# A change to a kernel

A Trainium2 kernel in raw Bass. Each change is traced through the code before it is run; then its result is given, and at the end why.

## The inputs

From the reference program:

~~~python
D_MODEL = 1024
BATCH = 1
SEQ = 1024
DEPTH = 1
MEM_LEN = 256
MIX_WIDTH = D_MODEL
FOX_HEADS = 8
FOX_HEAD_DIM = (MIX_WIDTH // 2) // FOX_HEADS
FOX_WIDTH = FOX_HEADS * FOX_HEAD_DIM
GDN_HEADS = 4
GDN_HEAD_DIM = (MIX_WIDTH // 2) // GDN_HEADS
GDN_WIDTH = GDN_HEADS * GDN_HEAD_DIM
CONV_WIDTH = 4
GDN_CHUNK = 64
Q_BLOCK = 128
XATTN_HEADS = 4
XATTN_HEAD_DIM = 128
XATTN_WIDTH = XATTN_HEADS * XATTN_HEAD_DIM
D_FF = 4 * D_MODEL
EPS = 1e-6
NEG_INF = -1e30
IN_SIZES = [3 * FOX_WIDTH, FOX_HEADS, 3 * GDN_WIDTH, GDN_HEADS, GDN_HEADS, GDN_WIDTH]
IN_DIM = sum(IN_SIZES)
IN_OFFSETS = [int(o) for o in np.cumsum(IN_SIZES)[:-1]]
kernel_name = "hymba_fox_gdn_memxattn_block"
_drawn_inputs = setup_inputs
def setup_inputs(seed: int = 0) -> dict:
    key = jax.random.key(seed)
    ks = jax.random.split(key, 26)
    L = DEPTH
    f32 = jnp.float32
    def nrm(k, shape, scale):
        return jax.random.normal(k, shape, f32) * scale
    def gain(k, dim):
        return 1.0 + 0.02 * jax.random.normal(k, (L, dim), f32)
    dt = jnp.exp(jax.random.uniform(ks[10], (L, GDN_HEADS), f32,
                                    minval=np.log(0.001), maxval=np.log(0.1)))
    return {
        "x": nrm(ks[0], (BATCH, SEQ, D_MODEL), 1.0),
        "mem": nrm(ks[1], (BATCH, MEM_LEN, D_MODEL), 1.0),
        "norm_mix_g": gain(ks[2], D_MODEL),
        "w_in": nrm(ks[3], (L, D_MODEL, IN_DIM), D_MODEL ** -0.5),
        "fox_qnorm_g": gain(ks[4], FOX_HEAD_DIM),
        "fox_knorm_g": gain(ks[5], FOX_HEAD_DIM),
        "fox_f_bias": 2.0 + 0.5 * jax.random.normal(ks[6], (L, FOX_HEADS), f32),
        "fox_onorm_g": gain(ks[7], FOX_HEAD_DIM),
        "gdn_conv_w": nrm(ks[8], (L, CONV_WIDTH, 3 * GDN_WIDTH), CONV_WIDTH ** -0.5),
        "gdn_A_log": jnp.log(jax.random.uniform(ks[9], (L, GDN_HEADS), f32, minval=1.0, maxval=16.0)),
        "gdn_dt_bias": dt + jnp.log(-jnp.expm1(-dt)),
        "gdn_onorm_g": gain(ks[11], GDN_HEAD_DIM),
        "w_out": nrm(ks[12], (L, MIX_WIDTH, D_MODEL), MIX_WIDTH ** -0.5),
        "norm_xattn_g": gain(ks[13], D_MODEL),
        "mem_norm_g": gain(ks[14], D_MODEL),
        "w_cq": nrm(ks[15], (L, D_MODEL, XATTN_WIDTH), D_MODEL ** -0.5),
        "w_ckv": nrm(ks[16], (L, D_MODEL, 2 * XATTN_WIDTH), D_MODEL ** -0.5),
        "xattn_qnorm_g": gain(ks[17], XATTN_HEAD_DIM),
        "xattn_knorm_g": gain(ks[18], XATTN_HEAD_DIM),
        "w_co": nrm(ks[19], (L, XATTN_WIDTH, D_MODEL), XATTN_WIDTH ** -0.5),
        "norm_mlp_g": gain(ks[20], D_MODEL),
        "w_mlp1": nrm(ks[21], (L, D_MODEL, D_FF), D_MODEL ** -0.5),
        "w_mlp2": nrm(ks[22], (L, D_FF, D_MODEL), D_FF ** -0.5),
    }
def setup_inputs(seed=0):
    import zlib
    import numpy as np
    out = dict(_drawn_inputs(seed))
    spreads = {}
    factors = {'fox_qnorm_g': 6.38,
     'fox_knorm_g': 5.479,
     'fox_onorm_g': 4.646,
     'gdn_onorm_g': 7.529,
     'norm_xattn_g': 8.0,
     'mem_norm_g': 8.0,
     'xattn_qnorm_g': 8.0,
     'xattn_knorm_g': 8.0,
     'norm_mlp_g': 10.775}
    for name, (base, spread) in spreads.items():
        noise = np.random.default_rng([zlib.crc32(name.encode()), seed]).standard_normal(out[name].shape)
        drawn = base * np.exp(spread * noise) if base else spread * noise
        out[name] = __import__('jax').numpy.asarray(drawn.astype(out[name].dtype))
    for name, factor in factors.items():
        out[name] = (out[name] * factor).astype(out[name].dtype)
    return out
~~~

## The kernel

This version passes the check below. Parts that the changes do not touch are left out, as marked.

~~~python
import math
from contextlib import ExitStack
import concourse.bass as bass
from concourse import mybir
F32 = mybir.dt.float32
F32R = mybir.dt.float32r
BF16 = mybir.dt.bfloat16
ALU = mybir.AluOpType
ACT = mybir.ActivationFunctionType
AX = mybir.AxisListType
P = 128
D = 1024
S = 1024
KT = D // P
NT = S // P
HALF = 512
FH, FD = 8, 64
GH, GD = 4, 128
XH, XD = 4, 128
# ... lines 20 to 23 left out
ONE = 1
# ... lines 25 to 28 left out
CONV = 4
LEVELS = 7
GK, GQ, GV, FQ, FK, FV, GZ = range(7)
STEP_TILES = 7
# ... lines 33 to 36 left out
T_OUT = T_MIX + STEPS * STEP_TILES
# ... lines 38 to 43 left out
PHASES = [(T_MIX, STEPS, STEP_TILES), (T_OUT, (T_MLP - T_OUT) // 4, 4),
# ... lines 45 to 48 left out
V_MIX, V_XAT, V_MEM, V_MLP = 0, 8, 16, 24
V_CONV = 32
V_GON, V_XQ, V_XK = 80, 81, 82
V_BIAS = 83
V_ALOG = 99
# ... lines 54 to 75 stand in the diff
        prep += [(name, h) for h in range(2)]
    for l in range(1, LEVELS):
        for name in ("lt", "tlt", "tt"):
            prep += [(name, h, l) for h in range(2)]
    for name in ("w", "u"):
        prep += [(name, h) for h in range(2)]
    for h in range(2):
        for c in range(4):
            scan += [("read", h, c), ("write", h, c)]
# ... lines 85 to 90 stand in the diff
            out.append(fill[at][0])
            due += fill[at][2]
            at += 1
    out += [p for p, _, _ in fill[at:]]
    return out + [("gdn_norm",)]
SCHEDULE = mixer_schedule()
TURNS = {}
for _u in range(2 * NT):
# ... lines 99 to 101 left out
def build_layer(nc, xt, memt, wstream, wgate, consts, vecs, out):
    with ExitStack() as ctx:
        def sb(name, shape, dt=F32, c=ctx):
            return c.enter_context(nc.sbuf_tensor(name, shape, dt))
        def sem(name):
            return ctx.enter_context(nc.semaphore(name))
# ... lines 108 to 110 left out
        h_hi = sb("h_hi", [P, KT, S], F32R)
        h_lo = sb("h_lo", [P, KT, S], F32R)
        x = sb("x", [P, KT, S])
# ... lines 114 to 120 left out
        mix = ExitStack()
        msb = lambda name, shape, dt=F32: sb(name, shape, dt, mix)
        xf = x[:, :, :].rearrange("p k s -> p (k s)")
        gk, gq, gv, gz = (xf[:, S * n:S * (n + 1)] for n in range(4))
# ... lines 125 to 130 stand in the diff
        kb_tok = halves(msb("kb_tok", [P, S]))
        n_tok = halves(msb("n_tok", [P, S]))
        tmT_both = halves(msb("tmT", [P, S]))
        qe_tok, tmT = tmT_both, chunks(tmT_both)
# ... lines 135 to 141 stand in the diff
        g_sc = msb("g_sc", [P, 6, NT])
        f_in = msb("f_in", [P, S])
        qk_tok = msb("qk_tok", [P, 2, NT, 2, QA])
        qkT = msb("qkT", [QA, 2, 2, S])
        v_tok = msb("v_tok", [P, NT, 2, FD + 1])
        probs = msb("probs", [P, 2, S])
        probsT = msb("probsT", [P, 4, HALF])
        o_tok = msb("o_tok", [P, NT, 2, FD])
        f_ss = msb("f_ss", [P, NT * 2])
        f_ln = msb("f_ln", [P, NT * 2])
        f_r = msb("f_r", [P, NT * 2])
        nmax = msb("nmax", [P, 2])
        rl = msb("rl", [P, 2])
        gain_q = msb("gain_q", [P, FD])
        gate_w = msb("gate_w", [P, KT, GATES])
        gate_hi = msb("gate_hi", [P, KT, GATES], F32R)
        gate_lo = msb("gate_lo", [P, KT, GATES], F32R)
        gates_tok = msb("gates_tok", [P, NT, GATES])
        ga = msb("ga", [P, NT, GATES])
        gb = msb("gb", [P, NT, GATES])
        glog = msb("glog", [P, NT, FH + GH])
        cum = msb("cum", [P, NT, FH + GH])
        tot = msb("tot", [P, NT, FH + GH])
        carry = msb("carry", [P, NT, FH])
        cumf = msb("cumf", [P, 2, STEPS, NT, 2])
        a_exp = msb("a_exp", [P, GH])
        gsc = msb("gsc", [P, 6, GH, NT])
        conv_taps = msb("conv_taps", [P, 3, CONV])
# ... lines 170 to 176 left out
        tmp = tsb("tmp", [P, 2, S])
# ... lines 178 to 188 left out
        mixed = nc.dram_tensor("mixed", (KT, P, S), F32, kind="Internal").ap()
# ... lines 190 to 194 left out
        w_split = sem("w_split")
        w_used = sem("w_used")
# ... lines 197 to 199 left out
        gained = sem("gained")
        n_sq, n_sum, n_ps, n_ln, n_rms, n_h, n_hi, n_lo = (
            sem(f"norm_{s}") for s in ("sq", "sum", "ps", "ln", "rms", "h", "hi", "lo"))
        gate_ps, gate_rows, gate_turned, gate_dve, gate_act, cum_ps, cum_read = (
# ... lines 204 to 211 stand in the diff
            sem(s) for s in ("f_sq", "f_ssd", "f_lnd", "f_rd", "qk_scaled", "q_gained", "qk_cum", "v_copied"))
        qkT_turned, qkT_copied = sem("qkT_turned"), sem("qkT_copied")
        scores_ready, max_ready, probs_ready, turned, o_done, rl_ready, o_read = (
            sem(s) for s in ("scores_ready", "max_ready", "probs_ready", "turned", "o_done", "rl_ready", "o_read"))
        probT_by = [sem("probT_act"), sem("probT_dve")]
        o_sq, o_ss, o_ln, o_r, o_scaled, o_normed, o_turned, o_staged = (
            sem(s) for s in ("o_sq", "o_ss", "o_ln", "o_r", "o_scaled", "o_normed", "o_turned", "o_staged"))
        stored_f, stored_g = sem("stored_f"), sem("stored_g")
        g_full = {6: sem("g_full6"), 7: sem("g_full7")}
        g_empty = {6: sem("g_empty6"), 7: sem("g_empty7")}
# ... lines 222 to 232 left out
        xq_squared, xq_sums, xq_ln, xq_rms, xq_ready, xs_ready, xmax_ready, xe_ready, xr_ready = (
            sem(s) for s in ("xq_squared", "xq_sums", "xq_ln", "xq_rms", "xq_ready", "xs_ready", "xmax_ready",
                             "xe_ready", "xr_ready"))
        xp_ready, xp_turned, xpT_act, xpT_dve, xo_done, xo_hi, xo_lo, co_even, w2_even = (
            sem(s) for s in ("xp_ready", "xp_turned", "xpT_act", "xpT_dve", "xo_done", "xo_hi", "xo_lo", "co_even",
# ... lines 238 to 243 left out
        for piece in SCHEDULE:
# ... lines 245 to 278 left out
        def copy_turned(eng, copy, i, u, g):
# ... lines 280 to 282 left out
            before = next((v for (v, w), d in TURNS.items() if d == c - 4), -1)
            eng.wait_ge(o_done, ONE + i * 16 + before + 1)
            copy(probsT[:, c % 4, 0:width], ps[:, 4 + c % 2, 0:width]).then_inc(probT_by[c % 2], 1)
        def norm_act(act, q, n, src, src_ready, gain, hi, lo, acc, scratch, bank):
# ... lines 287 to 292 left out
            for b in range(0, n, HALF):
                w = min(HALF, n - b)
                op = nc.scalar.activation(acc[:, b:b + w], ps[:, bank + b // HALF, 0:w], ACT.Ln, bias=eps_t[:, :],
                                          scale=1.0 / D)
# ... lines 297 to 346 left out
        def tail_tensor(pe, split_product):
# ... lines 348 to 358 left out
            with pe.Fori(0, OUT_TILES // 4) as it:
                for j in range(4):
                    pe.wait_ge(w_split, ONE + it * 4 + T_OUT + j + 1)
                    pe.wait_ge(tail_read, it * 4 + j + 1)
                    op = product(stream_slot(1, j), 0, range(KT), j, h_hi, h_lo,
                                 before=(lambda k: pe.wait_ge(mixed_lo, k + 1)) if j == 0 else None)
# ... lines 365 to 367 left out
            for hd in range(XH):
# ... lines 369 to 371 left out
                product(stream_slot(1, hd), 0, range(KT), hd, hm_hi, hm_lo, MEM,
                        before=(lambda k: pe.wait_ge(n_lo, KT + k + 1)) if hd == 0 else None).then_inc(w_used, 1)
# ... lines 374 to 391 left out
            with pe.Fori(0, XH // 2) as it:
                for j in range(2):
                    pe.wait_ge(w_split, ONE + it * 2 + T_CQ + j + 1)
                    pe.wait_ge(xq_ready, ONE + it * 2)
                    product(stream_slot(1, j), 0, range(KT), j, h_hi, h_lo,
                            before=(lambda k: pe.wait_ge(n_lo, 2 * KT + k + 1)) if j == 0 else None).then_inc(w_used, 1)
# ... lines 398 to 442 left out
            with pe.Fori(0, FF_GROUPS) as it:
                for j in range(FF_PER):
                    pe.wait_ge(w_split, ONE + it * 8 + T_MLP + j + 1)
                    pe.wait_ge(tail_read, it * 8 + 17 + j)
                    product(stream_slot(2, j), 0, range(KT), j, h_hi, h_lo,
                            before=(lambda k: pe.wait_ge(n_lo, 3 * KT + k + 1)) if j == 0 else None).then_inc(w_used, 1)
                for j in range(KT):
# ... lines 450 to 456 left out
                    op = product(stream_slot(2, m), 4 * (j % 2), range(FF_PER), j % 4, part_hi, part_lo,
                                 before=(lambda k: pe.wait_ge(ff_lo, ONE + it * 4 + k + 1)) if j == 0 else None)
# ... lines 459 to 461 left out
        def tail_scalar(act):
# ... lines 463 to 482 left out
            for b in range(2):
                nc.scalar.activation(kv[:, 0, HALF * b:HALF * (b + 1)], ps[:, 2 * b + 1, :], ACT.Ln, bias=eps_t[:, :],
                                     scale=1.0 / XD).then_inc(kv_ln, 1)
# ... lines 486 to 492 left out
            with act.Fori(0, XH // 2) as it:
# ... lines 494 to 501 left out
                for j in range(2):
# ... lines 503 to 505 left out
                    for b in range(2):
                        nc.scalar.activation(rms[:, HALF * b:HALF * (b + 1)], ps[:, 6 + b, :], ACT.Ln, bias=eps_t[:, :],
                                             scale=1.0 / XD).then_inc(xq_ln, 1)
# ... lines 509 to 534 left out
        def tail_vector(dve):
            tt_ = nc.vector.tensor_tensor
# ... lines 537 to 561 left out
            with dve.Fori(0, XH // 2) as it:
# ... lines 563 to 566 left out
                for j in range(2):
                    for g in range(2):
# ... lines 569 to 580 left out
                        at = bass.ds(it * 2 + j, 1)
# ... lines 582 to 584 left out
            with dve.Fori(0, CO_TILES // 2) as it:
                for j in range(4):
# ... lines 587 to 591 left out
                    tt_(m, m, bank2(2 * j), ALU.add).then_inc(tail_read, 1)
            norm_add(dve, *norm_mlp)
            norm_apply(dve, *norm_mlp)
            with dve.Fori(0, FF_GROUPS) as it:
                for j in range(FF_PER):
                    dve.wait_ge(ff_sq, it * 4 + j + 1)
                    if j == 0:
                        dve.wait_ge(w_used, ONE + it * 8 + T_MLP)
                    nc.vector.tensor_copy(part_hi[:, j, :], tmp[:, j % 2, :]).then_inc(ff_hi, 1)
                    dve.wait_ge(ff_hi, it * 4 + j + 1)
                    tt_(part_lo[:, j, :], tmp[:, j % 2, :], part_hi[:, j, :].bitcast(F32), ALU.subtract).then_inc(ff_lo, 1)
                for j in range(KT):
                    if j % 2:
                        dve.wait_ge(w_used, ONE + it * 8 + T_MLP + FF_PER + j // 2 + 1)
# ... lines 606 to 608 left out
                    tt_(x[:, j, :], x[:, j, :], bank2(2 * (j % 4)), ALU.add).then_inc(tail_read, 1)
        block = ctx.enter_context(nc.Block())
        @block.sync
        def _(sp):
# ... lines 613 to 617 left out
            for phase, (first, turns, per) in enumerate(PHASES):
                with sp.Fori(0, turns) as it:
                    for m in range(per):
                        t = it * per + first + m
                        slot = stream_slot(phase, m)
                        sp.wait_ge(w_split, ONE + (t if phase == 0 and m == 0 else t - 1))
                        sp.dma_start(raw[:, slot, :], wstream[bass.ds(t, 1)].rearrange("a p n -> (a p) n")
                                     ).then_inc(raw_loaded[slot], 16)
            for k in range(KT):
                sp.wait_ge(tail_read, 12 + KT + (FF_GROUPS - 1) * KT + k + 1)
                sp.dma_start(out[k], x[:, k, :]).then_inc(stored, 16)
# ... lines 629 to 635 stand in the diff
            nc.gpsimd.tensor_scalar(gate_hi[:, :, :], gate_w[:, :, :], 1.0, 1.0, ALU.mult, ALU.mult
                                    ).then_inc(gatew_rounded, 1)
            pool.wait_ge(gatew_rounded, 1)
            nc.gpsimd.tensor_tensor(gate_lo[:, :, :], gate_w[:, :, :], gate_hi[:, :, :].bitcast(F32),
                                    ALU.subtract).then_inc(gatew_split, 1)
            for phase, (first, turns, per) in enumerate(PHASES):
                with pool.Fori(0, turns) as it:
                    for m in range(per):
                        t = it * per + first + m
                        slot = stream_slot(phase, m)
                        pool.wait_ge(w_used, ONE + (t if phase == 0 and m == 0 else t - 1))
                        pool.wait_ge(raw_loaded[slot], 16 * loads(phase, it, m))
                        pool.nop(nofuse=True)
                        nc.gpsimd.tensor_scalar(flat(w_hi[:, slot, :, :]), raw[:, slot, :], 1.0, 1.0,
                                                ALU.mult, ALU.mult).then_inc(w_rounded, 1)
                        pool.wait_ge(w_rounded, t + 1)
                        nc.gpsimd.tensor_tensor(flat(w_lo[:, slot, :, :]), raw[:, slot, :],
                                                flat(w_hi[:, slot, :, :]).bitcast(F32),
                                                ALU.subtract).then_inc(w_split, 1)
        @block.tensor
        def _(pe):
            mm = nc.tensor.matmul
            def split_product(dst, slot, kts, rhs_hi, rhs_lo, n, first, last, w0=0):
                for j, k in enumerate(kts):
                    for a, (w, r) in enumerate(((w_hi, rhs_hi), (w_hi, rhs_lo), (w_lo, rhs_hi))):
                        op = mm(dst, w[:, slot, w0 + j, :], r(k), start=(first and j == 0 and a == 0),
# ... lines 662 to 684 left out
            with pe.Fori(0, STEPS) as i:
                def proj(m, q):
                    t = i * STEP_TILES + m
                    if q == 0:
                        pe.wait_ge(w_split, ONE + t + 1)
                        if m < 2:
                            pe.wait_ge(o_read, ONE + i * 16)
                        else:
                            pe.wait_ge(proj_read, i * STEP_TILES + m - 1)
                    for b in range(2):
                        cols = slice(HALF * b, HALF * (b + 1))
                        op = split_product(ps[:, 2 * (m % 2) + b, :], m % 2, (2 * q, 2 * q + 1),
                                           lambda k: h_hi[:, k, cols], lambda k: h_lo[:, k, cols], HALF,
# ... lines 698 to 703 stand in the diff
                        pe.wait_ge(o_staged, ONE + i)
                    elif t == 1:
                        pe.wait_ge(qk_scaled, i * 2 + 1)
                    else:
# ... lines 708 to 712 left out
                def fox_out(t):
# ... lines 714 to 726 left out
                def scores(u):
                    hh, n = divmod(u, NT)
                    b0 = 2 * (u % 2)
                    if u == 0:
                        pe.wait_ge(qkT_copied, i * 4 + 4)
                        pe.wait_ge(proj_read, i * STEP_TILES + 7)
                    if u >= 2:
                        pe.wait_ge(o_read, ONE + i * 16 + u - 1)
# ... lines 735 to 741 left out
                def turn(u):
# ... lines 743 to 753 left out
                def values(u):
# ... lines 755 to 784 left out
                def k_in(h):
                    pe.wait_ge(silu_done, ONE + i * 4 + 1)
                    turn4(("k_in", h), 6 + h, chunk(gk[:, HALF * h:HALF * (h + 1)]))
                def k_t(h):
                    pe.wait_ge(g_empty[6 + h], empty(i, ("k_in", h), 6 + h))
                    turn4(("k_t", h), 6 + h, chunk(n_tok[h]))
                def kb_t(h):
                    pe.wait_ge(g_tok[h], i * 4 + 1)
                    turn4(("kb_t", h), 6 + h, chunk(kb_tok[h]))
                def q_in(h):
                    pe.wait_ge(silu_done, ONE + i * 4 + 2)
                    turn4(("q_in", h), 6 + h, chunk(gq[:, HALF * h:HALF * (h + 1)]))
                def q_t(h):
                    pe.wait_ge(g_empty[6 + h], empty(i, ("q_in", h), 6 + h))
                    turn4(("q_t", h), 6 + h, chunk(n_tok[h]))
                def qe_t(h):
                    pe.wait_ge(g_tok[h], i * 4 + 4)
                    turn4(("qe_t", h), 6 + h, chunk(qe_tok[h]))
                def v_in(h):
                    pe.wait_ge(silu_done, ONE + i * 4 + 3)
                    turn4(("v_in", h), 6 + h, chunk(gv[:, HALF * h:HALF * (h + 1)]))
                def decay_(h):
                    piece, b = ("decay", h), 6 + h
# ... lines 808 to 814 left out
                def kk(h):
                    times4(("kk", h), 6 + h, chunk(kT[h]), chunk(kbT[h]), P)
                def kq(h):
                    times4(("kq", h), 6 + h, chunk(kT[h]), chunk(qT[h]), P)
                def t_first(h):
# ... lines 820 to 834 left out
                def read(h, c):
                    piece = ("read", h, c)
                    if c == 0:
                        pe.wait_ge(g_empty[6 + h], empty(i, ("w", h), 6 + h))
                    pe.wait_ge(g_empty[6], free(i, piece, 6))
                    mm(ps[:, 6, 0:P], wT[h][:, P * c:P * (c + 1)], state[:, :], start=True, stop=True
                       ).then_inc(g_full[6], 1)
                    pe.wait_ge(g_empty[7], free(i, piece, 7))
                    mm(ps[:, 7, 0:P], state[:, :], qeT[h][:, P * c:P * (c + 1)], start=True, stop=False)
                def write(h, c):
                    pe.wait_ge(g_empty[6], empty(i, ("read", h, c), 6))
# ... lines 846 to 848 left out
                       ).then_inc(g_full[7], 1)
                def gdn_norm():
                    pe.wait_ge(gn_sq, i + 1)
                    for b in range(2):
# ... lines 853 to 859 stand in the diff
                        "kq": kq, "t_first": t_first, "lt": lt_, "tlt": tlt, "tt": tt, "w": w_, "u": u_,
                        "read": read, "write": write, "gdn_norm": gdn_norm}
                for name, *args in SCHEDULE:
                    step[name](*args)
            tail_tensor(pe, split_product)
        @block.scalar
        def _(act):
# ... lines 867 to 869 left out
            nc.scalar.copy(f_in[0:GATES, :], bank2(0)[0:GATES, :]).then_inc(gate_rows, 1)
            act.wait_ge(gate_dve, 1)
            nc.scalar.activation(flat(ga[:, :, :]), flat(gates_tok[:, :, :]), ACT.Abs).then_inc(gate_act, 1)
            act.wait_ge(gate_act, 1)
            nc.scalar.activation(flat(ga[:, :, :]), flat(ga[:, :, :]), ACT.Exp, scale=-1.0).then_inc(gate_act, 1)
            act.wait_ge(gate_act, 2)
            nc.scalar.activation(flat(ga[:, :, :]), flat(ga[:, :, :]), ACT.Ln, bias=1.0).then_inc(gate_act, 1)
            nc.scalar.activation(a_exp[:, :], vec[:, V_ALOG:V_ALOG + GH], ACT.Exp).then_inc(gate_act, 1)
            act.wait_ge(gate_dve, 3)
            nc.scalar.activation(gsc[:, K_BETA, :, :], gb[:, :, FH:FH + GH].rearrange("p n g -> p g n"), ACT.Exp
                                 ).then_inc(gate_act, 1)
            act.wait_ge(gate_dve, 6)
            for kind, src in ((K_EG, cum), (K_EGL, tot), (K_EKD, glog)):
                nc.scalar.activation(gsc[:, kind, :, :], src[:, :, FH:].rearrange("p n g -> p g n"), ACT.Exp
                                     ).then_inc(gate_act, 1)
            with act.Fori(0, STEPS) as i:
                def proj(m, q):
                    if q < 3:
                        return
                    act.wait_ge(w_used, ONE + i * STEP_TILES + m + 1)
# ... lines 890 to 911 stand in the diff
                    act.wait_ge(done_ln, n)
                    nc.scalar.activation(f_r[:, :], f_ln[:, :], ACT.Exp, scale=-0.5).then_inc(done_r, 1)
                def fox_in(t):
                    act.wait_ge(fox_turned, i * 3 + t + 1)
                    if t == 2:
                        nc.scalar.copy(v_tok[:, :, :, 0:FD], bank2(4).rearrange("p (n h d) -> p n h d", h=2, d=FD)
# ... lines 918 to 924 left out
                def fox_out(t):
                    for hh in range(2):
                        act.wait_ge(qkT_turned, i * 4 + 2 * t + hh + 1)
                        nc.scalar.copy(qkT[:, t, hh, :], bank2(4)[0:QA, :]).then_inc(qkT_copied, 1)
                def scores(u):
                    pass
                def turn(u):
                    width = P * (u % NT + 1)
                    act.wait_ge(max_ready, i * 16 + u + 1)
                    nc.scalar.activation(probs[:, u % 2, 0:width], bank2(2 * (u % 2))[:, 0:width], ACT.Exp,
                                         bias=nmax[:, u % 2:u % 2 + 1]).then_inc(probs_ready, 1)
# ... lines 936 to 939 left out
                def values(u):
                    pass
                def fox_norm():
                    act.wait_ge(o_read, ONE + i * 16 + 16)
# ... lines 944 to 946 left out
                def fox_store():
                    act.wait_ge(o_turned, i + 1)
                    nc.scalar.copy(f_in[:, :], bank2(4)).then_inc(o_staged, 1)
                    act.wait_ge(o_staged, ONE + i + 1)
# ... lines 951 to 956 left out
                def k_in(h):
# ... lines 958 to 960 left out
                def q_in(h):
                    act.wait_ge(g_full[6 + h], full(i, ("q_in", h), 6 + h))
                    nc.scalar.activation(qe_tok[h], ps[:, 6 + h, :], ACT.Square).then_inc(g_sqd[h], 1)
                    rsqrt4(h, i * 2 + 2, qbias[:, 0:1])
                def copy_out(piece, b, dst):
                    act.wait_ge(g_full[b], full(i, piece, b))
                    nc.scalar.copy(dst, ps[:, b, :]).then_inc(g_empty[b], 1)
                def k_t(h):
                    copy_out(("k_t", h), 6 + h, kT[h])
                def kb_t(h):
                    copy_out(("kb_t", h), 6 + h, kbT[h])
                def q_t(h):
                    copy_out(("q_t", h), 6 + h, qT[h])
                def qe_t(h):
                    copy_out(("qe_t", h), 6 + h, qeT[h])
                def decay_(h):
                    b = 6 + h
                    act.wait_ge(g_full[b], full(i, ("decay", h), b))
                    for c in range(4):
                        op = nc.scalar.activation(decay[h][:, P * c:P * (c + 1)], ps[:, b, P * c:P * (c + 1)], ACT.Exp,
                                                  bias=g_sc[:, K_NGC, 4 * h + c:4 * h + c + 1])
                    op.then_inc(g_empty[b], 1)
                def t_first(h):
                    copy_out(("t_first", h), 6 + h, qT[h])
# ... lines 985 to 988 left out
                def write(h, c):
                    act.wait_ge(g_full[7], full(i, ("write", h, c), 7))
                    nc.scalar.copy(gv[:, HALF * h + P * c:HALF * h + P * (c + 1)], ps[:, 7, 0:P]).then_inc(g_empty[7], 1)
                def gdn_norm():
                    act.wait_ge(g_empty[7], free(i, ("gdn_norm",), 7))
                    act.wait_ge(g_empty[6], free(i, ("gdn_norm",), 6))
                    nc.scalar.activation(gk, gv, ACT.Square).then_inc(gn_sq, 1)
                    for b in range(2):
                        act.wait_ge(g_full[6 + b], full(i, ("gdn_norm",), 6 + b))
                        nc.scalar.activation(gq[:, HALF * b:HALF * (b + 1)], ps[:, 6 + b, :], ACT.Ln, bias=eps_t[:, :],
                                             scale=1.0 / GD).then_inc(g_empty[6 + b], 1)
                    for b in range(2):
                        act.wait_ge(g_empty[6 + b], ONE + i * count[6 + b] + count[6 + b])
# ... lines 1002 to 1008 stand in the diff
                for name, *args in SCHEDULE:
                    if name in step:
                        step[name](*args)
            tail_scalar(act)
        @block.vector
        def _(dve):
            tt_ = nc.vector.tensor_tensor
            ts_ = nc.vector.tensor_scalar
            stt = nc.vector.scalar_tensor_tensor
# ... lines 1018 to 1023 left out
            nc.vector.memset(g_in[:, 0:CONV - 1], 0.0)
            nc.vector.tensor_copy(neg_b[:, 0, :], cst[:, C_NEGF:C_NEGF + P])
            nc.vector.tensor_copy(neg_b[:, 1, :], cst[:, C_NEGG:C_NEGG + P])
            stt(gain_q[:, :], vec[:, V_FQ:V_FQ + FD], FD ** -0.5, vec[:, V_FK:V_FK + FD], ALU.mult, ALU.mult)
# ... lines 1028 to 1031 left out
            tt_(gates_tok[:, :, :], ps[:, 2, 0:NT * GATES].rearrange("p (n g) -> p n g", g=GATES),
                vec[:, V_BIAS:V_BIAS + GATES].unsqueeze(1).to_broadcast([P, NT, GATES]), ALU.add).then_inc(gate_dve, 1)
            dve.wait_ge(gate_act, 3)
            dve.wait_ge(gate_dve, 1)
            stt(flat(gb[:, :, :]), flat(gates_tok[:, :, :]), 0.0, flat(ga[:, :, :]), ALU.min, ALU.subtract).then_inc(gate_dve, 1)
# ... lines 1037 to 1042 left out
            stt(glog[:, :, FH:], gates_tok[:, :, FH + GH:], -1.0,
                a_exp[:, :].unsqueeze(1).to_broadcast([P, NT, GH]), ALU.mult, ALU.mult).then_inc(gate_dve, 1)
# ... lines 1045 to 1050 left out
            tt_(glog[:, :, FH:], tot[:, :, FH:], cum[:, :, FH:], ALU.subtract).then_inc(gate_dve, 1)
            ts_(gsc[:, K_NGC, :, :], cum[:, :, FH:].rearrange("p n g -> p g n"), -1.0, None, ALU.mult)
            nc.vector.memset(carry[:, 0, :], 0.0).then_inc(gate_dve, 1)
            for n in range(1, NT):
                dve.wait_ge(gate_dve, 6 + n)
                tt_(carry[:, n, :], carry[:, n - 1, :], tot[:, n - 1, 0:FH], ALU.add).then_inc(gate_dve, 1)
            dve.wait_ge(gate_dve, 6 + NT)
            pairs = lambda t: t[:, :, 0:FH].rearrange("p n (s h) -> p s n h", h=2)
            for hh in range(2):
                op = tt_(cumf[:, 0, :, :, hh], pairs(cum)[:, :, :, hh], pairs(carry)[:, :, :, hh], ALU.add)
            op.then_inc(gate_dve, 1)
            dve.wait_ge(gate_dve, 7 + NT)
            ts_(cumf[:, 1, :, :, :].rearrange("p s n h -> p (s n h)"), cumf[:, 0, :, :, :].rearrange("p s n h -> p (s n h)"),
                -1.0, None, ALU.mult).then_inc(gate_dve, 1)
            dve.wait_ge(gate_dve, 8 + NT)
            dve.wait_ge(gate_act, 8)
            with dve.Fori(0, STEPS) as i:
                nc.vector.tensor_copy(g_sc[:, :, :], gsc[:, :, bass.ds(i, 1), :].rearrange("p k a n -> p k (a n)")
                                      ).then_inc(head_ready, 1)
                for t in range(2):
                    nc.vector.tensor_copy(qk_tok[:, t, :, :, FD + 1 - t],
# ... lines 1072 to 1091 stand in the diff
                    for j in range(CONV):
                        tap = conv_taps[:, part, j:j + 1]
# ... lines 1094 to 1103 stand in the diff
                    if t == 2:
                        return
                    n = i * 2 + t + 1
                    dve.wait_ge(f_sq, n)
                    nc.vector.tensor_reduce(f_ss[:, :], tok16(o_tok[:, :, :, :]), AX.X, ALU.add).then_inc(f_ssd, 1)
                    dve.wait_ge(f_rd, n)
                    dst = tok16(qk_tok[:, t, :, :, 0:FD])
                    tt_(dst, bank2(4).rearrange("p (n d) -> p n d", d=FD), bc(f_r[:, :], FD), ALU.mult).then_inc(qk_scaled, 1)
                    if t == 0:
                        dve.wait_ge(qk_scaled, n)
                        tt_(dst, dst, gain_q[:, :].unsqueeze(1).to_broadcast([P, NT * 2, FD]), ALU.mult
                            ).then_inc(q_gained, 1)
                def scores(u):
# ... lines 1117 to 1120 left out
                def turn(u):
# ... lines 1122 to 1124 left out
                def values(u):
                    hh, n = divmod(u, NT)
                    src = ps[:, 2 * (u % 2), :]
                    dve.wait_ge(o_done, ONE + i * 16 + u + 1)
                    nc.vector.reciprocal(rl[:, u % 2:u % 2 + 1], src[:, FD:FD + 1]).then_inc(rl_ready, 1)
                    dve.wait_ge(rl_ready, i * 16 + u + 1)
                    ts_(o_tok[:, n, hh, :], src[:, 0:FD], rl[:, u % 2:u % 2 + 1], None, ALU.mult).then_inc(o_read, 1)
                def fox_norm():
# ... lines 1133 to 1137 left out
                    tt_(o16, o16, bc(f_r[:, :], FD), ALU.mult).then_inc(o_scaled, 1)
# ... lines 1139 to 1148 left out
                def k_in(h):
# ... lines 1150 to 1157 left out
                def kb_t(h):
                    dve.wait_ge(g_full[6 + h], full(i, ("kb_t", h), 6 + h))
                    tt_(four(kb_tok[h]), four(kb_tok[h]), per_chunk(K_EG, h), ALU.mult).then_inc(g_tok[h], 1)
                def q_in(h):
# ... lines 1162 to 1166 left out
                def v_in(h):
# ... lines 1168 to 1170 left out
                def kk(h):
# ... lines 1172 to 1174 left out
                    dve.wait_ge(g_empty[b], empty(i, ("kk", h), b))
# ... lines 1176 to 1178 left out
                    tt_(tmT[h], tmT[h], ident.unsqueeze(1).to_broadcast([P, 4, P]), ALU.add).then_inc(t_init[h], 1)
                def kq(h):
                    b = 6 + h
                    dve.wait_ge(g_full[b], full(i, ("kq", h), b))
                    tt_(intra[h], ps[:, b, :], decay[h], ALU.mult).then_inc(g_empty[b], 1)
                def lt_(h, l):
# ... lines 1185 to 1187 left out
                    tt_(lt_t[h], ps[:, b, 0:4 * (P // 2)].rearrange("p (c n) -> p c n", c=4),
                        cst[:, c0:c0 + P // 2].unsqueeze(1).to_broadcast([P, 4, P // 2]), ALU.mult).then_inc(g_empty[b], 1)
                def tlt(h, l):
# ... lines 1191 to 1193 left out
                    tt_(first, first, blocks(ps[:, b, 0:4 * (P // 2)].rearrange("p (c n) -> p c n", c=4), l),
                        ALU.subtract).then_inc(g_empty[b], 1)
                def u_(h):
                    b = 6 + h
                    dve.wait_ge(g_full[b], full(i, ("u", h), b))
                    nc.vector.tensor_copy(qT[h], ps[:, b, :]).then_inc(g_empty[b], 1)
                def read(h, c):
                    dve.wait_ge(g_full[6], full(i, ("read", h, c), 6))
                    if c == 0:
                        dve.wait_ge(g_empty[6 + h], empty(i, ("u", h), 6 + h))
                    tt_(vnew[:, :], u_tok[h][:, c, :], ps[:, 6, 0:P], ALU.subtract).then_inc(g_empty[6], 1)
                def write(h, c):
                    dve.wait_ge(g_full[6], full(i, ("write", h, c), 6))
                    n = 4 * h + c
                    stt(state[:, :], state[:, :], g_sc[:, K_EGL, n:n + 1], ps[:, 6, 0:P], ALU.mult, ALU.add
                        ).then_inc(g_empty[6], 1)
                def gdn_norm():
                    dve.wait_ge(gn_rms, i + 1)
                    stt(gv, gv, vec[:, V_GON:V_GON + 1], gq, ALU.mult, ALU.mult).then_inc(gn_scaled, 1)
                    dve.wait_ge(gn_scaled, i + 1)
                    tt_(gz, gz, gv, ALU.mult).then_inc(g_out, 1)
# ... lines 1215 to 1221 stand in the diff
                    if name in step:
                        step[name](*args)
            tail_vector(dve)
_NAMES = ["xt", "memt", "wstream", "wgate", "consts", "vecs"]
def _consts(np):
# ... lines 1227 to 1229 left out
    for l in range(1, LEVELS):
# ... lines 1231 to 1233 left out
        parts.append(r // s == col[None, :] // s + 1)
# ... lines 1235 to 1240 left out
def kernel(**inputs):
# ... lines 1242 to 1262 left out
    bias = np.concatenate([a["fox_f_bias"][0], np.zeros(GH, np.float32), a["gdn_dt_bias"][0]])
# ... lines 1264 to 1283 left out
~~~

## The check

Each version is built for the chip and then run in the instruction-level simulator with its race detector on. The run must end, and the outputs must be finite and agree with the reference within bounds. A version can fail by a data race, a semaphore race, a deadlock, NaN or inf, wrong values, a read of memory that it has not written, or a refusal by the build. The simulator fills memory that was never written with NaN and refuses most reads of bytes that still belong to an earlier tile. The race detector takes semaphore waits and drains, with what follows from them, as order. Queue order serves between TensorE's matmuls and transposes, except in the row-tile case below; on another engine it does not order a compute instruction's write after an earlier compute instruction's read, whatever the distance. It also counts as data races, when nothing orders them, two engines on one PSUM bank and 32-partition quadrant, reads included; two matmuls from different row tiles of one tiling mode into one bank and quadrant; and two Pool instructions in which different Q7 cores both read or both write the same 16 partitions, the cores being counted from each operand's start partition. A wait on an engine's compute instruction covers its earlier compute instructions. Most reads of SBUF or PSUM bytes last written under another tensor's name are refused, padding included.

## Change 1, to the kernel above

~~~diff
--- before.py
+++ after.py
@@ -54,22 +54,34 @@
 V_FQ, V_FK, V_FO = 103, 167, 231
 V_END = 295
 K_G, K_NGC, K_EG, K_EGL, K_EKD, K_BETA = range(6)
-LEAD, SPACE_PREP, SPACE_SCAN = 2.0, 1.2, 1.9
+DEEP = False
+LEAD, SPACE_PREP, SPACE_SCAN = 2.5, 1.2, 2.4
 PREPARE = ["k_in", "k_t", "kb_t", "q_in", "q_t", "qe_t", "v_in", "decay", "kk", "kq", "t_first"]
 def mixer_schedule():
     tile = 4 * 2.6
     main = []
+    def project(m, between=()):
+        before = {GQ: 0, GV: 1, FQ: 2}.get(m)
+        for q in range(4):
+            main.append((("proj", m, q), tile / 4))
+            if before is not None and q < 3:
+                main.append((("silu", before, q), 0.0))
+            main.extend(between[q:q + 1])
     for m in (GK, GQ, GV, FQ):
-        main += [(("proj", m, q), tile / 4) for q in range(4)]
+        project(m)
     for m, others in ((FK, [("fox_in", 0)]), (FV, [("fox_in", 1), ("fox_out", 0)]),
                       (GZ, [("fox_in", 2), ("fox_out", 1)])):
-        main += [(("proj", m, q), tile / 4) for q in range(4)] + [(o, 1.0) for o in others]
-    main += [(("scores", 0), 0.3)]
+        project(m, [(o, 1.0) for o in others] if DEEP else ())
+        if not DEEP:
+            main += [(o, 1.0) for o in others]
+    main += [(("scores", 0), 0.5)]
     for u in range(2 * NT):
         n = u % NT + 1
         if u + 1 < 2 * NT:
-            main.append((("scores", u + 1), 0.2 * ((u + 1) % NT + 1)))
-        main += [(("turn", u), 0.11 * n), (("values", u), 0.11 * n)]
+            main.append((("scores", u + 1), 0.1 + 0.43 * ((u + 1) % NT + 1)))
+        main += [(("turn", u), 0.11 * n), (("values", u), 0.22 * n)]
+        if u < 3:
+            main.append((("silu", 3, u), 0.0))
     main += [(("fox_norm",), 1.0), (("fox_store",), 1.0)]
     prep, scan = [], []
     for name in PREPARE:
@@ -85,6 +97,10 @@
     fill = [(p, LEAD, SPACE_PREP) for p in prep] + [(p, LEAD, SPACE_SCAN) for p in scan]
     out, now, due, at = [], 0.0, 2 * tile + LEAD, 0
     for piece, cost in main:
+        if piece[0] == "values" and at < len(fill):
+            out.append(fill[at][0])
+            due += fill[at][2]
+            at += 1
         out.append(piece)
         now += cost
         while at < len(fill) and now >= due:
@@ -125,6 +141,8 @@
         halves = lambda ap: [ap[:, HALF * h:HALF * (h + 1)] for h in range(2)]
         chunks = lambda aps: [ap.rearrange("p (c n) -> p c n", n=P) for ap in aps]
         kd, qeT, vb = halves(gk), halves(gq), halves(gv)
+        g_in = msb("g_in", [P, CONV - 1 + S])
+        silu_scratch = [gz, gz, gz, g_in[:, CONV - 1:]]
         kT, kbT, qT, decay = (halves(xf[:, S * n:S * (n + 1)]) for n in range(4, 8))
         intra, wT, u_tok = kT, kbT, chunks(qT)
         lt, tm = chunks(kbT), chunks(qT)
@@ -135,7 +153,6 @@
         lt_t = [ap[:, 0:4 * (P // 2)].rearrange("p (c n) -> p c n", c=4) for ap in n_tok]
         state = msb("state", [P, P])
         vnew = msb("vnew", [P, P])
-        g_in = msb("g_in", [P, CONV - 1 + S])
         g_ss = msb("g_ss", [P, 2, 4])
         g_ln = msb("g_ln", [P, 2, 4])
         g_r = msb("g_r", [P, 2, 4])
@@ -204,8 +221,9 @@
             sem(s) for s in ("gate_ps", "gate_rows", "gate_turned", "gate_dve", "gate_act", "cum_ps", "cum_read"))
         proj_read = sem("proj_read")
         conv_acc = sem("conv_acc")
-        silu_exp = sem("silu_exp")
-        silu_den = sem("silu_den")
+        conv_done = sem("conv_done")
+        silu_act = sem("silu_act")
+        silu_arg = sem("silu_arg")
         silu_done = sem("silu_done")
         fox_turned = sem("fox_turned")
         f_sq, f_ssd, f_lnd, f_rd, qk_scaled, q_gained, qk_cum, v_copied = (
@@ -629,7 +647,7 @@
             sp.wait_ge(stored, 16 * KT)
         @block.gpsimd
         def _(pool):
-            for s in (w_split, w_used, o_read, silu_done, o_staged, o_done, g_empty[6], g_empty[7], xq_ready, xo_lo,
+            for s in (w_split, w_used, o_read, conv_done, silu_done, o_staged, o_done, g_empty[6], g_empty[7], xq_ready, xo_lo,
                       xo_done, ff_lo, xpT_act, xpT_dve, stored_f, stored_g):
                 pool.sem_inc(s, ONE)
             pool.wait_ge(gatew_loaded, 16)
@@ -698,6 +716,8 @@
                                            q == 0, q == 3, w0=2 * q)
                     if q == 3:
                         op.then_inc(w_used, 1)
+                def silu(c, part):
+                    pass
                 def fox_in(t):
                     pe.wait_ge(proj_read, i * STEP_TILES + FQ + t + 1)
                     if t == 0:
@@ -853,7 +873,7 @@
                         pe.wait_ge(g_empty[6 + b], free(i, ("gdn_norm",), 6 + b))
                         mm(ps[:, 6 + b, :], ones, gk[:, HALF * b:HALF * (b + 1)], start=True, stop=True
                            ).then_inc(g_full[6 + b], 1)
-                step = {"proj": proj, "fox_in": fox_in, "fox_out": fox_out, "scores": scores, "turn": turn,
+                step = {"proj": proj, "silu": silu, "fox_in": fox_in, "fox_out": fox_out, "scores": scores, "turn": turn,
                         "values": values, "fox_norm": fox_norm, "fox_store": fox_store, "k_in": k_in,
                         "k_t": k_t, "kb_t": kb_t, "q_in": q_in, "q_t": q_t, "qe_t": qe_t, "v_in": v_in,
                         "decay": decay_, "kk": kk,
@@ -890,22 +910,36 @@
                     src = bank2(2 * (m % 2))
                     if m in (GK, GQ, GV):
                         c = (GK, GQ, GV).index(m)
-                        act.wait_ge(silu_done, ONE + i * 4 + c)
+                        act.wait_ge(conv_done, ONE + i * 3 + c)
                         nc.scalar.copy(g_in[:, CONV - 1:], src).then_inc(proj_read, 1)
-                        act.wait_ge(conv_acc, i * 12 + 4 * c + 4)
-                        dst = (gk, gq, gv)[c]
-                        nc.scalar.activation(g_in[:, CONV - 1:], dst, ACT.Exp, scale=-1.0).then_inc(silu_exp, 1)
                     elif m == GZ:
                         act.wait_ge(silu_done, ONE + i * 4 + 3)
                         act.wait_ge(stored_g, ONE + i * 16)
-                        nc.scalar.copy(gz, src).then_inc(silu_exp, 1)
-                        nc.scalar.activation(g_in[:, CONV - 1:], src, ACT.Exp, scale=-1.0).then_inc(proj_read, 1)
+                        nc.scalar.copy(gz, src).then_inc(proj_read, 1)
                     else:
                         if m == FQ:
                             act.wait_ge(stored_f, ONE + i * 16)
                         else:
                             act.wait_ge(fox_turned, i * 3 + m - FQ)
                         nc.scalar.copy(f_in[:, :], src).then_inc(proj_read, 1)
+                def silu(c, part):
+                    dst, t = (gk, gq, gv, gz)[c], silu_scratch[c]
+                    if part == 0:
+                        if c < 3:
+                            act.wait_ge(conv_done, ONE + i * 3 + c + 1)
+                            act.wait_ge(silu_done, ONE + i * 4 + c)
+                            act.wait_ge(stored_g, ONE + i * 16)
+                        else:
+                            act.wait_ge(proj_read, i * STEP_TILES + GZ + 1)
+                            act.wait_ge(conv_done, ONE + i * 3 + 3)
+                        nc.scalar.activation(t, dst, ACT.Abs).then_inc(silu_act, 1)
+                        act.wait_ge(silu_act, i * 16 + c * 4 + 1)
+                        nc.scalar.activation(t, t, ACT.Exp, scale=-1.0).then_inc(silu_act, 1)
+                        act.wait_ge(silu_act, i * 16 + c * 4 + 2)
+                        nc.scalar.activation(t, t, ACT.Ln, bias=1.0).then_inc(silu_act, 1)
+                    elif part == 1:
+                        act.wait_ge(silu_arg, i * 4 + c + 1)
+                        nc.scalar.activation(t, t, ACT.Exp).then_inc(silu_act, 1)
                 def rsqrt16(scale, done_ss, done_ln, done_r, n):
                     act.wait_ge(done_ss, n)
                     nc.scalar.activation(f_ln[:, :], f_ss[:, :], ACT.Ln, bias=eps_t[:, :], scale=scale).then_inc(done_ln, 1)
@@ -1002,7 +1036,7 @@
                     nc.scalar.activation(gq, gq, ACT.Exp, scale=-0.5).then_inc(gn_rms, 1)
                     act.wait_ge(g_out, i + 1)
                     act.dma_start(mixed[bass.ds(i + STEPS, 1)].rearrange("a p n -> (a p) n"), gz).then_inc(stored_g, 16)
-                step = {"proj": proj, "fox_in": fox_in, "fox_out": fox_out, "scores": scores, "turn": turn,
+                step = {"proj": proj, "silu": silu, "fox_in": fox_in, "fox_out": fox_out, "scores": scores, "turn": turn,
                         "values": values, "fox_norm": fox_norm, "fox_store": fox_store, "k_in": k_in,
                         "k_t": k_t, "kb_t": kb_t, "q_in": q_in, "q_t": q_t, "qe_t": qe_t, "decay": decay_, "t_first": t_first,
                         "tt": tt, "w": w_, "write": write, "gdn_norm": gdn_norm}
@@ -1072,20 +1106,10 @@
                                           cumf[:, t, bass.ds(i, 1), :, :].rearrange("p a n h -> p (a n) h")
                                           ).then_inc(qk_cum, 1)
                 nc.vector.memset(state[:, :], 0.0).then_inc(head_ready, 1)
-                def silu_rest(c, dst):
-                    den = g_in[:, CONV - 1:]
-                    ts_(den, den, 1.0, None, ALU.add).then_inc(silu_den, 1)
-                    dve.wait_ge(silu_den, i * 8 + 2 * c + 1)
-                    nc.vector.reciprocal(den, den).then_inc(silu_den, 1)
-                    dve.wait_ge(silu_den, i * 8 + 2 * c + 2)
-                    tt_(dst, dst, den, ALU.mult).then_inc(silu_done, 1)
                 def proj(m, q):
-                    if q < 3 or m in (FQ, FK, FV):
+                    if q < 3 or m not in (GK, GQ, GV):
                         return
                     dve.wait_ge(proj_read, i * STEP_TILES + m + 1)
-                    if m == GZ:
-                        silu_rest(3, gz)
-                        return
                     c = (GK, GQ, GV).index(m)
                     dst = (gk, gq, gv)[c]
                     part = (1, 0, 2)[c]
@@ -1094,10 +1118,17 @@
                         if j == 0:
                             ts_(dst, g_in[:, 0:S], tap, None, ALU.mult).then_inc(conv_acc, 1)
                         else:
-                            dve.wait_ge(conv_acc, i * 12 + 4 * c + j)
-                            stt(dst, g_in[:, j:j + S], tap, dst, ALU.mult, ALU.add).then_inc(conv_acc, 1)
-                    dve.wait_ge(silu_exp, i * 4 + c + 1)
-                    silu_rest(c, dst)
+                            dve.wait_ge(conv_acc, i * 9 + 3 * c + j)
+                            stt(dst, g_in[:, j:j + S], tap, dst, ALU.mult, ALU.add).then_inc(
+                                conv_acc if j < CONV - 1 else conv_done, 1)
+                def silu(c, part):
+                    dst, t = (gk, gq, gv, gz)[c], silu_scratch[c]
+                    if part == 1:
+                        dve.wait_ge(silu_act, i * 16 + c * 4 + 3)
+                        stt(t, dst, 0.0, t, ALU.min, ALU.subtract).then_inc(silu_arg, 1)
+                    elif part == 2:
+                        dve.wait_ge(silu_act, i * 16 + c * 4 + 4)
+                        tt_(dst, dst, t, ALU.mult).then_inc(silu_done, 1)
                 def tok16(t):
                     return t.rearrange("p n h d -> p (n h) d")
                 def fox_in(t):
@@ -1215,7 +1246,7 @@
                 nc.vector.tensor_copy(conv_taps[:, :, :], conv_all[:, :, bass.ds(i, 1), :].rearrange("p t a j -> p t (a j)")
                                       ).then_inc(head_ready, 1)
                 dve.wait_ge(head_ready, i * 3 + 3)
-                step = {"proj": proj, "fox_in": fox_in, "scores": scores, "turn": turn, "values": values,
+                step = {"proj": proj, "silu": silu, "fox_in": fox_in, "scores": scores, "turn": turn, "values": values,
                         "fox_norm": fox_norm, "k_in": k_in, "kb_t": kb_t, "q_in": q_in, "v_in": v_in, "kk": kk, "kq": kq,
                         "lt": lt_, "tlt": tlt, "u": u_, "read": read, "write": write, "gdn_norm": gdn_norm}
                 for name, *args in SCHEDULE:
~~~

### Trace

1. The hunks, in order.
 - Schedule: `LEAD` 2.0 to 2.5 and `SPACE_SCAN` 1.9 to 2.4. New `project()` puts `("silu", c, q)` after `proj` q of GQ, GV and FQ. `scores` and `values` costs change, `("silu", 3, u)` follows `values` 0..2, and one fill piece goes before each `values`.
 - Buffers: `g_in` moves up under the same name. `silu_scratch` is gz for c=0..2 and `g_in[:, 3:]` for c=3.
 - Semaphores: `silu_exp` and `silu_den` go; `conv_done`, `silu_act` and `silu_arg` come. Pool adds ONE to `conv_done`.
 - PE: empty `silu`, entered in `step`.
 - ACT: `proj` loses its Exp parts, the GZ copy increments `proj_read`, and `silu` has parts 0 and 1.
 - DVE: `silu_rest` goes, the last conv tap increments `conv_done`, and `silu` has parts 1 and 2.

2. Does the new arithmetic compute silu? The scratch goes |x|, exp(-|x|), ln(1+exp(-|x|)). Then `stt(t, dst, 0.0, t, ALU.min, ALU.subtract)` gives min(x,0) minus that, which is log sigmoid. Exp, then `tt_(dst, dst, t, ALU.mult)`, gives x·sigmoid(x). All operands are fp32 in SBUF over 1024 columns, so they are legal.

3. Do the counts agree? `conv_acc` gets 3 per part (j=0,1,2). For c=0, i=0 the waits are 1, 2, 3; for c=2 they are 7, 8, 9; for i=1, c=0 they start at 10, as `i * 9 + 3 * c + j` says. `conv_done` gets 3 per step. `silu_act` gets 4 per c: Abs, Exp, Ln, Exp. The DVE waits +3 before the min/subtract and +4 before the multiply. `silu_arg` gets one per c. These are consistent.

4. Is gz free as scratch? `silu(0,0)` waits `stored_g` ONE+i*16, so the previous step's store has read gz. `silu(1,0)` waits `silu_done` ONE+i*4+1, after the multiply that read the scratch. The GZ copy waits `silu_done` ONE+i*4+3. All the overwrites are covered.

5. Is g_in free for `silu(3,0)`? It waits `conv_done` ONE+i*3+3, so the last conv has read it. The next step's GK copy into g_in waits `conv_done` ONE+i*3. The previous DVE `silu(3,2)` read g_in; at the step's end ACT waits `g_out`, incremented by a later DVE instruction, which covers that read.

6. The schedule, by hand. `tile` is 10.4 and each `proj` piece costs 2.6. The silu pieces cost 0.0. The first `due` is 20.8+2.5 = 23.3, and each prep piece adds 1.2. The prep order is name-major with h inside: k_in 0,1; k_t 2,3; kb_t 4,5; q_in 6,7; q_t 8,9; qe_t 10,11; v_in 12,13. The loop appends a main piece, adds its cost, and then emits every fill piece with `now >= due`, before the next main piece.

7. Does k_in come after `silu(0,2)`? `silu(0,2)` follows `proj(GQ,2)` at now=18.2. k_in(0) is due at 23.3 and is emitted after `proj(GV,0)` at 23.4. Order holds.

8. Does q_in come after `silu(1,2)`? `silu(1,2)` follows `proj(GV,2)` at 28.6. q_in(0) is due at 23.3+7.2 = 30.5 and is emitted after `proj(GV,3)` at 31.2. That is also in order.

9. Does v_in come after `silu(2,2)`? `silu(2,2)` is the main piece after `proj(FQ,2)`. v_in(0) is due at 23.3+14.4 = 37.7 and v_in(1) at 38.9. After `proj(FQ,1)` now is 14·2.6 = 36.4, too early. After `proj(FQ,2)` now is 15·2.6 = 39.0, so both are emitted there. SCHEDULE therefore holds `proj(FQ,2)`, `qe_t(1)`, `v_in(0)`, `v_in(1)`, `silu(2,2)`, `proj(FQ,3)`.

10. What does that order do on the engines? PE's v_in(0) runs `pe.wait_ge(silu_done, ONE + i * 4 + 3)`. At i=0 the level needed is ONE+3. Pool gives ONE, `silu(0,2)` and `silu(1,2)` give two, and the third comes only from the `silu(2,2)` multiply, `tt_(dst, dst, t, ALU.mult).then_inc(silu_done, 1)`, on DVE. In DVE's stream v_in(0) and v_in(1) stand before that multiply, because DVE walks the same SCHEDULE and its `step` holds `"v_in": v_in`.

11. Does DVE's v_in(0) wait for PE? Its body is left out. ACT's `step` has no v_in, so DVE is the engine that takes PE's turned result from bank 6. The printed DVE siblings wait `g_full` first, as in `kb_t` and `kq`. With such a wait the cycle is closed: DVE v_in(0) needs `g_full[6]` from PE v_in(0), that needs `silu_done` ONE+3, and that needs DVE `silu(2,2)`, later in the same stream. The Trainium skill's page on PSUM says the VectorE queue is strict FIFO, so nothing lets the later multiply pass. Without such a wait, the read of bank 6 would not be ordered after PE's write.

12. Did the earlier version have this cycle? Its third silu finished inside `proj(GV,3)` at 31.2, while v_in was due at 22.8+14.4 = 37.2. The split and its placement after the FQ pieces made it.

13. The remaining places. `silu(3,0..2)` follow values 0..2, after `proj(GZ,3)`, and only `gdn_norm` at the end reads gz. The fill piece before `values` begins only in the attention part. Neither is reached first.

14. The cycle is met in the first step on every schedule, with no dependence on timing: PE at `silu_done`, DVE at v_in(0), and ACT soon behind them. The data paths in steps 4 and 5 look ordered. The forecast is a deadlock, with the unseen body of DVE's v_in as the only reservation.

Verdict before the run: it deadlocks (chance of passing: 4 in 100).

### Result

The version deadlocked.

~~~text
DeadlockException: Deadlock detected!
simulate(): machine quiescent with 6 timeline(s) still parked — deadlock:
  Core 0: PE waits for DVE, DVE waits for PE.
  The program has branches, so an instruction said to be still to come may never run.
  Core 0: PE is stuck at I-945 (RegisterAlu, just before kernel.py:796): silu_done (Sem139) is 3 and must be >= 4. DVE I-4398 (TensorTensor, kernel.py:1131) adds 1 on each pass of its loop, and DVE is stuck in that loop at I-4500; 3 more instructions would add to it.
  Core 0: DVE is stuck at I-4500 (TensorTensor, kernel.py:1201): g_full6 (Sem170) is 6 and must be >= 7. PE I-770 (Matmult, kernel.py:796) adds 1 on each pass of its loop, and PE is stuck in that loop at I-945; 47 more instructions would add to it.
  Core 0: SP is stuck at I-5424 (FusedRegOps, just before kernel.py:642): w_split (Sem113) is 6 and must be >= 8. PL I-300 (TensorTensor, kernel.py:670) adds 1 on each pass of its loop, and PL is stuck in that loop at I-5451; 18 more instructions would add to it.
  Core 0: PL is stuck at I-5451 (FusedRegOps, just before kernel.py:667): w_used (Sem114) is 4 and must be >= 5. PE I-686 (Matmult, kernel.py:679) adds 1 on each pass of its loop, and PE is stuck in that loop at I-945; 30 more instructions would add to it.
  Core 0: ACT is stuck at I-3521 (EventSemaphore, just before kernel.py:924): w_used (Sem114) is 4 and must be >= 5. PE I-686 (Matmult, kernel.py:679) adds 1 on each pass of its loop, and PE is stuck in that loop at I-945; 30 more instructions would add to it.
~~~

## Trying a fix

Steps 9 to 11 name the fault. PE parks at silu_done 3, needing 4; DVE I-4500 parks at g_full6 6, needing 7, and owes that increment itself. A repair must schedule silu(2,2) before v_in(0); emitting each silu piece before its proj piece does so at 36.4, under 37.7.

~~~diff
--- before.py
+++ after.py
@@ -64,7 +64,7 @@
         before = {GQ: 0, GV: 1, FQ: 2}.get(m)
         for q in range(4):
-            main.append((("proj", m, q), tile / 4))
             if before is not None and q < 3:
                 main.append((("silu", before, q), 0.0))
+            main.append((("proj", m, q), tile / 4))
             main.extend(between[q:q + 1])
     for m in (GK, GQ, GV, FQ):
~~~

With silu(2,2) ahead of proj(FQ,2), DVE reaches the third multiply before either v_in, so PE's wait for silu_done can be met. ACT and DVE do nothing in proj for q below 3, and silu(c,0) still follows the convolution of its part. No count or buffer size changes. The remaining risk is an ordering fault in left-out lines or in the denser attention schedule, which the deadlock would have hidden. Chance of passing: 84 in 100.

The patched version passed the check.

The pass shows that the order `silu(2,2)` before `v_in` ends the deadlock and that no second fault lay behind it in the simulator; the patched version was not run on a chip. The patch cures the fault. It also moves the eight other silu pieces, whose order was already right, and gives up one `proj` piece of spacing before each. The fill loop, `while at < len(fill) and now >= due:`, still tests no dependency, so a smaller `LEAD` or `SPACE_PREP` could bring the fault back.

## Why change 1 failed

The rule comes from the code. PE, ACT and DVE walk one `SCHEDULE`. A piece may stand before the one that supplies it only if the supplying engine reaches the supply without waiting for the engine that is parked. Here DVE's own `v_in` waits for PE, so `v_in` has to stand after `silu(2,2)`. Before the change each silu finished inside the last `proj` piece of its own part, well ahead of its filler, and only that distance protected `v_in`. A chip would be expected to hang too (not run): the waits are real semaphores, and the Trainium skill's PSUM page states that the VectorE queue is strict FIFO.

The trace in hindsight. The forecast of a deadlock was right. Steps 9 and 10 decided it, and both hold. The recount also confirms steps 7, 8 and 12.

Step 11 rested on the left-out body of DVE's `v_in` and inferred its `g_full` wait from siblings. The message settles that doubt, since DVE is parked on `g_full6`.

Of the orderings in steps 4 and 5, the failing run reached only the first step's reuse of gz as scratch. It did not reach the GZ copy, `silu(3,0)` or the next step. The patched version ran through all of these and passed with the race detector on, which bears those steps out in the simulator. The trace named no second fault, and none showed.

To carry over. When one static schedule orders several engines and a change splits a producer into later pieces, compute the emit time of each filler that waits for it and check that it falls after the producer's last piece, or else that nothing the producing engines do before that piece needs the waiting engine to go on. Fillers released by a cost model carry no dependency unless the code tests for one.
